# A change to a kernel

A Trainium2 kernel in raw Bass. Each change is traced through the code before it is run; then its result is given, and at the end why.

## The inputs

From the reference program:

~~~python
D_MODEL = 1024
BATCH = 1
SEQ = 512
DEPTH = 2
N_MIXERS = 2
N_NSA_LAYERS = (DEPTH + 1) // 2
N_FOX_LAYERS = DEPTH // 2
HEAD_DIM = 64
N_HEADS = D_MODEL // HEAD_DIM
HQ = N_HEADS * HEAD_DIM
NSA_GROUPS = 4
NSA_REP = N_HEADS // NSA_GROUPS
NSA_KV = NSA_GROUPS * HEAD_DIM
CMP_LEN = 32
CMP_STRIDE = 16
SEL_LEN = 64
N_SEL = 16
WINDOW = 512
PHI_HIDDEN = 256
Q_CHUNK = 64
N_BRANCH = 3
NSA_PROJ = HQ + 6 * NSA_KV + N_BRANCH * N_HEADS
FORCE_SCORE = 1e4
FOX_BLOCK = 128
FOX_PROJ = 3 * HQ + N_HEADS
D_FF = 2816
CONV_WIDTH = 3
ROPE_THETA = 10000.0
ALPHA = (2 * DEPTH) ** 0.25
BETA = (8 * DEPTH) ** -0.25
LN_EPS = 1e-5
kernel_name = "nsa_fox_interleaved_deepnorm_convffn"
_drawn_inputs = setup_inputs
def setup_inputs(seed: int = 0) -> dict:
    key = jax.random.key(seed)
    ks = jax.random.split(key, 24)
    nrm = jax.random.normal
    f32 = jnp.float32
    NA, NF = N_NSA_LAYERS, N_FOX_LAYERS
    return {
        "x": nrm(ks[0], (BATCH, SEQ, D_MODEL), f32),
        "nsa_w_in": nrm(ks[1], (NA, D_MODEL, NSA_PROJ), f32) * D_MODEL ** -0.5,
        "nsa_b_gate": nrm(ks[2], (NA, N_BRANCH * N_HEADS), f32) * 0.1,
        "nsa_pe": nrm(ks[3], (NA, CMP_LEN, HEAD_DIM), f32) * 0.1,
        "nsa_phik_w1": nrm(ks[4], (NA, CMP_LEN * HEAD_DIM, PHI_HIDDEN), f32) * (CMP_LEN * HEAD_DIM) ** -0.5,
        "nsa_phik_b1": nrm(ks[5], (NA, PHI_HIDDEN), f32) * 0.02,
        "nsa_phik_w2": nrm(ks[6], (NA, PHI_HIDDEN, HEAD_DIM), f32) * PHI_HIDDEN ** -0.5,
        "nsa_phiv_w1": nrm(ks[7], (NA, CMP_LEN * HEAD_DIM, PHI_HIDDEN), f32) * (CMP_LEN * HEAD_DIM) ** -0.5,
        "nsa_phiv_b1": nrm(ks[8], (NA, PHI_HIDDEN), f32) * 0.02,
        "nsa_phiv_w2": nrm(ks[9], (NA, PHI_HIDDEN, HEAD_DIM), f32) * PHI_HIDDEN ** -0.5,
        "nsa_w_o": nrm(ks[10], (NA, HQ, D_MODEL), f32) * HQ ** -0.5 * BETA,
        "fox_w_in": nrm(ks[11], (NF, D_MODEL, FOX_PROJ), f32) * D_MODEL ** -0.5,
        "fox_b_f": jax.random.uniform(ks[12], (NF, N_HEADS), f32, 1.0, 5.0),
        "fox_w_o": nrm(ks[13], (NF, HQ, D_MODEL), f32) * HQ ** -0.5 * BETA,
        "ffn_w_up": nrm(ks[14], (DEPTH, D_MODEL, 2 * D_FF), f32) * D_MODEL ** -0.5,
        "ffn_conv_w": nrm(ks[15], (DEPTH, CONV_WIDTH, 2 * D_FF), f32) * CONV_WIDTH ** -0.5,
        "ffn_conv_b": nrm(ks[16], (DEPTH, 2 * D_FF), f32) * 0.02,
        "ffn_w_down": nrm(ks[17], (DEPTH, D_FF, D_MODEL), f32) * D_FF ** -0.5 * BETA,
        "ln1_g": 1.0 + nrm(ks[18], (DEPTH, D_MODEL), f32) * 0.02,
        "ln1_b": nrm(ks[19], (DEPTH, D_MODEL), f32) * 0.02,
        "ln2_g": 1.0 + nrm(ks[20], (DEPTH, D_MODEL), f32) * 0.02,
        "ln2_b": nrm(ks[21], (DEPTH, D_MODEL), f32) * 0.02,
    }
def setup_inputs(seed=0):
    import zlib
    import numpy as np
    out = dict(_drawn_inputs(seed))
    spreads = {}
    factors = {'nsa_b_gate': 8.0,
     'nsa_pe': 5.609,
     'nsa_phik_w1': 2.995,
     'nsa_phik_b1': 58.251,
     'nsa_phik_w2': 2.926,
     'nsa_phiv_b1': 8.0,
     'ffn_conv_b': 6.115}
    for name, (base, spread) in spreads.items():
        noise = np.random.default_rng([zlib.crc32(name.encode()), seed]).standard_normal(out[name].shape)
        drawn = base * np.exp(spread * noise) if base else spread * noise
        out[name] = __import__('jax').numpy.asarray(drawn.astype(out[name].dtype))
    for name, factor in factors.items():
        out[name] = (out[name] * factor).astype(out[name].dtype)
    return out
~~~

## The kernel

This version passes the check below. Parts that the changes do not touch are left out, as marked.

~~~python
from contextlib import ExitStack
import concourse.bass as bass
from concourse import mybir
F32 = mybir.dt.float32
F32R = mybir.dt.float32r
BF16 = mybir.dt.bfloat16
ALU = mybir.AluOpType
ACT = mybir.ActivationFunctionType
AX = mybir.AxisListType
P = 128
D, SEQ, DEPTH = 1024, 512, 2
HD = 64
HEADS = D // HD
GROUPS, REP = 4, 4
# ... lines 15 to 20 left out
KB = D // P
QT = SEQ // P
# ... lines 23 to 25 left out
SCALE = HD ** -0.5
# ... lines 27 to 33 left out
C_FOX = C_DN0 + 3 * KB
# ... lines 35 to 39 left out
NSA_UNITS = HEADS * QT * 2
FOX_UNITS = HEADS * QT
NSA_ITEMS = 4 * GROUPS
NSHIFT = 5
# ... lines 44 to 49 stand in the diff
            return ctx.enter_context(nc.sbuf_tensor(name, shape, dt))
        def sem(name):
            return ctx.enter_context(nc.semaphore(name))
        xh = sb("xh", [P, KB, SEQ], F32R)
        xl = sb("xl", [P, KB, SEQ], F32R)
        raw = sb("raw", [P, R, KB, P])
        wh = sb("wh", [P, R, KB, P], F32R)
# ... lines 57 to 71 left out
        eps = sb("eps", [P, 1])
# ... lines 73 to 75 left out
        vcd = sb("vcd", [NCMP, GROUPS, HD])
        ghid = sb("ghid", [P, 2, GROUPS * NCMP])
        w2k = sb("w2k", [P, 2, HD])
        w2v = sb("w2v", [P, 2, HD])
        negmax = sb("negmax", [P, 4])
        psumrow = sb("psumrow", [P, 4])
        rinv = sb("rinv", [P, 4])
# ... lines 83 to 88 stand in the diff
            for n, phase in enumerate(phases):
                stay = ctx if n == len(phases) - 1 else ExitStack()
# ... lines 91 to 94 left out
        (prob, pth, ptl), (cstack,), (z,) = overlay(
            [("prob", [P, 4, SEQ], F32), ("pth", [P, 2, SEQ], F32R), ("ptl", [P, 2, SEQ], F32R)],
            [("cstack", [P, 4, SEQ], F32R)],
            [("z", [P, KB, SEQ], F32)])
# ... lines 99 to 107 stand in the diff
             ("kc2", [P, GROUPS, SEQ], F32), ("kp", [P, LP, GROUPS * NCMP], F32),
             ("wg_raw", [P, KB, NG], F32), ("wg_h", [P, KB, NG], F32R), ("wg_l", [P, KB, NG], F32R)],
            [("oh", [P, KB, SEQ], F32R), ("ol", [P, KB, SEQ], F32R)] + parities(nsa_state)
            + [("cosT", [P, SEQ], F32), ("sinT", [P, SEQ], F32)],
            [("oh2", [P, KB, SEQ], F32R), ("ol2", [P, KB, SEQ], F32R)] + parities(fox_state)
            + [("wf_raw", [P, KB, HEADS], F32), ("wf_h", [P, KB, HEADS], F32R), ("wf_l", [P, KB, HEADS], F32R),
               ("fz", [P, SEQ], F32), ("fe", [P, SEQ], F32), ("fone", [P, SEQ], F32), ("fcum", [P, SEQ], F32)],
            [("onat", [P, QT, D], F32)],
# ... lines 116 to 126 stand in the diff
        ua, ub, ga, gf = (work[:, n * SEQ:(n + 1) * SEQ] for n in range(4))
        zsum = work[:, 4 * SEQ:5 * SEQ]
        sq = work[:, 0:2 * SEQ].rearrange("p (a s) -> p a s", a=2)
        sqsum, shift = (work[:, n * SEQ:(n + 1) * SEQ] for n in (2, 3))
        rstd, std, var, delta = work[:, 0:SEQ], sqsum, shift, zsum
        BP, BX, BS, BT, BO = 0, 1, 2, 4, 6
# ... lines 133 to 135 left out
        s_wh = sem("w_hi")
        s_wl = sem("w_lo")
        s_wu = sem("w_used")
# ... lines 139 to 142 left out
        s_xn = [sem(f"x_landed{n}") for n in range(QT)]
# ... lines 144 to 158 left out
        s_r1 = sem("rope_cos")
        s_r2 = sem("rope_sin")
# ... lines 161 to 167 stand in the diff
        s_ri = sem("sum_inverse")
        s_pr = sem("probs")
# ... lines 170 to 217 left out
        s_sub = sem("centred_dve")
        s_subp = sem("centred_pool")
# ... lines 220 to 230 left out
        def _(sp):
# ... lines 232 to 307 left out
            sp.wait_ge(s_wu, C_FOX)
            sp.dma_start(wf_raw[:, :, :], w_fox[:, 3 * D:3 * D + HEADS].rearrange("(k p) c -> p k c", p=P)).then_inc(s_ld[6], 16)
# ... lines 310 to 316 left out
            def load_rows(pair, par, used):
                if used is not None:
                    sp.wait_ge(s_sc, used)
                sp.dma_start(biasq[par][2:4, :, :].bitcast(F32), t["cum"][0:2, bass.ds(2 * pair, 2), :]).then_inc(s_bl[par], 16)
                sp.dma_start(biask[par][0:2, :, :].bitcast(F32), t["cum"][2:4, bass.ds(2 * pair, 2), :]).then_inc(s_bl[par], 16)
# ... lines 322 to 331 left out
            for n in range(2 * QT):
                m, half = n % QT, n // QT
                sp.wait_ge((s_yc, s_yd)[m % 2], n // 2 + 1)
                sp.dma_start(out[0, m * P:(m + 1) * P, half * 512:(half + 1) * 512],
                             onat[:, m, half * 512:(half + 1) * 512]).then_inc(s_out, 16)
            sp.wait_ge(s_out, 16 * 2 * QT)
        @block.gpsimd
        def _(pool):
            def lo(c, slot, nk=KB):
                pool.wait_ge(s_wh, c + 1)
                nc.gpsimd.tensor_tensor(wl[:, slot, 0:nk, :], raw[:, slot, 0:nk, :],
                                        wh[:, slot, 0:nk, :].bitcast(F32), ALU.subtract).then_inc(s_wl, 1)
# ... lines 344 to 353 left out
            def rope_pool(g, k):
                n, par = 4 * g + k, g % 2
                rn = n - (n + 2) // 4
# ... lines 357 to 359 left out
                if n:
                    pool.wait_ge(s_pl, n)
                nc.gpsimd.tensor_tensor(rot1, tmpf if k == 0 else qf[par][:, k - 2, :], cosT[:, :], ALU.mult).then_inc(s_r1, 1)
                pool.wait_ge(s_r1, rn + 1)
                pool.wait_ge(s_r2, rn + 1)
# ... lines 365 to 375 stand in the diff
                if final:
                    return
                for k in XL_POOL:
                    pool.wait_ge(s_y, 8 * n + k + 1)
                    nc.gpsimd.tensor_tensor(xl[:, k, :], z[:, k, :], xh[:, k, :].bitcast(F32), ALU.subtract).then_inc(s_xp, 1)
# ... lines 381 to 400 left out
        def _(act):
# ... lines 402 to 407 left out
            def hi(c, slot, nk=KB, n=None):
                act.wait_ge(s_raw[slot], 16 * (landed(c) if n is None else n))
                if not isinstance(c, int) or c >= R:
                    act.wait_ge(s_wu, c - (R - 1))
                nc.scalar.activation(wh[:, slot, 0:nk, :], raw[:, slot, 0:nk, :], ACT.Copy).then_inc(s_wh, 1)
# ... lines 413 to 416 left out
            for k in range(KB):
                act.wait_ge(s_xt, k + 1)
                nc.scalar.activation(xh[:, k, :], ps[:, k, :], ACT.Copy).then_inc(s_xh, 1)
# ... lines 420 to 425 left out
            nc.scalar.activation(wg_h[:, :, :], wg_raw[:, :, :], ACT.Copy).then_inc(s_gw, 1)
            def cmp_source(c):
                act.wait_ge(s_wu, c + 1)
# ... lines 429 to 448 left out
            nc.scalar.activation(gate[:, :, :], gate[:, :, :], ACT.Exp, scale=-1.0).then_inc(s_ge, 1)
# ... lines 450 to 456 left out
            nc.scalar.activation(kcd[HD:P, :], ps[0:HD, 3, 0:GROUPS * NCMP], ACT.Copy).then_inc(s_cmpr, 1)
            def item_copy(g, k):
                n = 4 * g + k
                act.wait_ge(s_wu, 4 + n + 1)
                if n and k < 2:
                    act.wait_ge(s_pl, n)
                if g >= 2:
                    act.wait_ge(s_pv, 32 * (g - 1))
                if k < 2:
                    nc.scalar.activation(tmpf, ps[:, BP, :], ACT.Copy).then_inc(s_pf, 1)
                else:
                    nc.scalar.activation(qf[g % 2][:, k - 2, :], ps[:, BP, :], ACT.Copy, scale=SCALE).then_inc(s_pf, 1)
            def item_hi(g, k):
                n, par = 4 * g + k, g % 2
                if k == 1:
                    act.wait_ge(s_px, n + 1)
# ... lines 473 to 485 stand in the diff
                    act.wait_ge(s_pt, u - 3)
                i = loc[1]
                n = (i + 1) * P
                nc.scalar.activation(prob[:, loc[0] % 4, 0:n], ps[:, BS + loc[0] % 2, 0:n], ACT.Exp,
                                     bias=negmax[:, loc[0] % 4:loc[0] % 4 + 1],
                                     accum_out=psumrow[:, loc[0] % 4:loc[0] % 4 + 1]).then_inc(s_ex, 1)
            def unit_hi(u, loc):
# ... lines 493 to 496 left out
                nc.scalar.activation(pth[:, loc[0] % 2, 0:n], ps[:, BT + loc[0] % 2, 0:n], ACT.Copy).then_inc(s_pth, 1)
            def head_hi(u_end, par, half, pair, oh=oh):
                act.wait_ge(s_pv, u_end)
                nc.scalar.activation(oh[half * HD:(half + 1) * HD, pair, :] if isinstance(pair, int) else
                                     oh[half * HD:(half + 1) * HD, bass.ds(pair, 1), :].rearrange("p a s -> p (a s)"),
                                     ps[0:HD, BO + par, :], ACT.Copy).then_inc(s_oh, 1)
            def cmp_exp(H):
                act.wait_ge(s_cdf, H + 1)
                nc.scalar.activation(csm[:, :, :], csm[:, :, :], ACT.Exp).then_inc(s_ce, 1)
# ... lines 506 to 509 left out
            item_copy(0, 1)
            hi(8, 8 % R)
# ... lines 512 to 518 stand in the diff
            cmp_exp(0)
            item_copy(0, 3)
            for g in range(GROUPS):
                for v in range(32):
                    u, w = 32 * g + v, v % 8
                    item = (g, 3) if v < 8 else (g + 1, v // 8 - 1)
                    turned = v < 8 or g < GROUPS - 1
                    for x in ([0, 1, 2] if u == 0 else [v + 2]):
                        uu = 32 * g + x
                        if uu < NSA_UNITS:
                            unit_exp(uu, (uu, uu % 8 // 2))
# ... lines 530 to 536 stand in the diff
                    if w == 0:
                        act.wait_ge(s_ct, u // 8 + 1)
                        nc.scalar.activation(pct[0:NCMP, u // 8 % 2, :], ps[0:NCMP, BX, :], ACT.Copy).then_inc(s_cc, 1)
                    if w == 1 and u > 8:
                        head_hi(u - 1, (u // 8 - 1) % 2, (u // 8 - 1) % 2, (u // 8 - 1) // 2)
                    if turned and w == (2 if item[1] == 1 else 3):
                        item_hi(*item)
                    if g < GROUPS - 1 and w == 4:
# ... lines 545 to 553 stand in the diff
                    act.wait_ge(s_acc, 6 * n + max(k - 2, 1))
                nc.scalar.activation(sq[:, k % 2, :], z[:, k, :], ACT.Square).then_inc(s_sq, 1)
            def out_act(c0, n):
# ... lines 557 to 569 left out
            def ln_act(n, final):
                g0 = (n // 2) * 8 + (0 if n % 2 == 0 else 32)
                act.wait_ge(s_m2, 3 * n + 3)
                nc.scalar.activation(delta, ps[:, B_DELTA, :], ACT.Copy).then_inc(s_dl, 1)
                nc.scalar.activation(var, ps[:, B_DELTA, :], ACT.Square).then_inc(s_d2, 1)
                act.wait_ge(s_vr, n + 1)
                nc.scalar.activation(std, var, ACT.Sqrt, bias=eps[:, 0:1]).then_inc(s_std, 1)
                if n == 1:
                    act.wait_ge(s_ld[6], 64)
                    nc.scalar.activation(wf_h[:, :, :], wf_raw[:, :, :], ACT.Copy).then_inc(s_fw, 1)
                for k in range(KB):
                    if final and k in (3, 6):
                        continue
                    act.wait_ge(s_nrm, 8 * n + k + 1)
                    scale, bias = vecs[:, g0 + k:g0 + k + 1], vecs[:, g0 + 16 + k:g0 + 17 + k]
                    if final:
# ... lines 586 to 591 stand in the diff
                    jj = FB * l + j
                    if step:
                        hi_at(ca, 2, i, step)
                    act.wait_ge(s_wu, c + 1)
# ... lines 596 to 601 left out
                    nc.scalar.activation(ga, ua, ACT.Gelu_apprx_tanh).then_inc(s_gelu, 1)
                    hi_at(ca, 3, i, step)
                    act.wait_ge(s_wu, c + 2)
# ... lines 605 to 607 left out
                    nc.scalar.activation(gh[:, bass.ds(j, 1), :].rearrange("p a s -> p (a s)"), gf, ACT.Copy).then_inc(s_gh, 1)
# ... lines 609 to 637 left out
                square(n, 7)
            out_act(C_WO0, 0)
# ... lines 640 to 657 stand in the diff
                act.wait_ge(s_wu, c + 1)
                act.wait_ge(s_pl, n_lo)
                nc.scalar.activation(tmpf, ps[:, bank, :], ACT.Copy).then_inc(s_pf, 1)
            fox_value_copy(C_FOX + 2, NSA_ITEMS, BT + 1)
            act.wait_ge(s_px, NSA_ITEMS + 1)
            nc.scalar.activation(fvh[0][:, :, :], ps[:, BX, :].rearrange("p (m c) -> p m c", m=QT), ACT.Copy).then_inc(s_ph, 1)
            def fox_value_hi(par, nv, used):
                act.wait_ge(s_px, nv)
                act.wait_ge(s_pv, used)
                nc.scalar.activation(fvh[par][:, :, :], ps[:, BX, :].rearrange("p (m c) -> p m c", m=QT), ACT.Copy).then_inc(s_ph, 1)
            def fox_stages(pair, p0, i, step, first=False, more=True):
                par = p0 % 2
                U = NSA_UNITS + 8 * pair
                for v in range(8):
                    if more or v + 2 < 8:
                        unit_exp(U + v + 2, (v + 2, (v + 2) % 4))
                    if more and v == 7:
                        fox_value_copy(C_FOX + 3 * (pair + 1) + 2, NSA_ITEMS + 3 * (pair + 1))
                    unit_hi(U + v, (v, v % 4))
                    if v == 0 and not first:
                        fox_value_hi(par, NSA_ITEMS + pair + 1, U - 8)
                    if v == 1 and not first:
# ... lines 680 to 691 stand in the diff
            unit_exp(NSA_UNITS, (0, 0))
            unit_exp(NSA_UNITS + 1, (1, 1))
# ... lines 694 to 697 left out
            fox_stages(7, 7, 0, 0, more=False)
# ... lines 699 to 703 left out
            for half in range(2):
                for m in range(0, QT, 2):
                    act.wait_ge(s_yt, 4 * half + m + 1)
                    nc.scalar.activation(onat[:, m, half * 512:(half + 1) * 512], ps[:, 2 * m + half, :], ACT.Copy).then_inc(s_yc, 1)
        @block.tensor
        def _(pe):
            def mm3(o, ah, al, bh, bl, start, stop):
                nc.tensor.matmul(o, ah, bh, start=start, stop=False)
                nc.tensor.matmul(o, ah, bl, start=False, stop=False)
                return nc.tensor.matmul(o, al, bh, start=False, stop=stop)
# ... lines 714 to 720 left out
            def chunk(c, slot, bank, srch, srcl, k0=0, nk=KB, first=True, final=True):
# ... lines 722 to 725 left out
                last.then_inc(s_wu, 1)
            def kstep(c, slot, k, bank=BP):
# ... lines 728 to 730 left out
                if k == KB - 1:
                    last.then_inc(s_wu, 1)
            def x_fresh(n, k):
                if n == 0:
                    pe.wait_ge(s_x, k + 1)
                elif k in XL_DVE:
                    pe.wait_ge(s_x, KB + len(XL_DVE) * (n - 1) + XL_DVE.index(k) + 1)
                else:
                    pe.wait_ge(s_xp, len(XL_POOL) * (n - 1) + XL_POOL.index(k) + 1)
# ... lines 740 to 807 left out
            pe.wait_ge(s_pl, 1)
# ... lines 809 to 811 left out
            pe.wait_ge(s_pl, 2)
            item_turn(0, 2)
            def mask(bank, i, stop=True):
                return nc.tensor.matmul(ps[:, bank, i * P:(i + 1) * P], identb[:, :], causalb[:, :], start=False, stop=stop)
# ... lines 816 to 833 stand in the diff
                rows = slice(h % 2 * HD, h % 2 * HD + HD)
                n = min(H + 3, NSA_ITEMS) - 1
                if n % 4 == 1:
                    pe.wait_ge(s_pl, n + 1)
# ... lines 838 to 864 left out
            def nsa_pv(u):
                g, v = u // 32, u % 32
                h, i, br = v // 8, v % 8 // 2, v % 2
# ... lines 868 to 925 left out
            def out_pe(c0, heads, n, oh, ol):
                pe.wait_ge(s_ol, heads - 2)
                pe.wait_ge(s_ld[2], 16)
                for j in range(KB):
# ... lines 930 to 933 left out
                    for k in range(KB):
# ... lines 935 to 937 left out
                        if k == KB - 1:
                            last.then_inc(s_wu, 1)
                        ln_step(n, j, k)
                ln_pe(n)
            def ffn_pe(l, c_up, c_dn, fresh, n):
# ... lines 943 to 948 left out
                last.then_inc(s_wu, 2)
# ... lines 950 to 954 left out
                def down(j, bank, i=0, first=False):
                    if not first:
                        pe.wait_ge(s_z1, 8 * n + j + i - 1)
                    for r in range(3):
# ... lines 959 to 962 left out
                        for k in range(DN_BLOCKS[r]):
                            kk = 8 * r + k
                            last = mm3(ps[:, bank, :], wh[:, c % R, k, :], wl[:, c % R, k, :], gh[:, kk, :], gl[:, kk, :], kk == 0, kk == FB - 1)
                            if k == DN_BLOCKS[r] - 1:
                                last.then_inc(s_wu, 1)
# ... lines 968 to 979 left out
            for k in range(KB):
# ... lines 981 to 984 left out
                kstep(C_FOX, C_FOX % R, k)
                kstep(C_FOX + 1, (C_FOX + 1) % R, k, BX)
            def value_turn(n):
                pe.wait_ge(s_pf, n)
                for m in range(QT):
                    last = nc.tensor.transpose(ps[:, BX, m * P:(m + 1) * P], tmpf[:, m * P:(m + 1) * P], ident[:, :])
# ... lines 991 to 1007 stand in the diff
                h, i = v // 4, v % 4
                if i == 0:
                    pe.wait_ge(s_ol, HEADS + 2 * pair + h - 1)
                if v == 0:
                    pe.wait_ge(s_pl, NSA_ITEMS + 3 * pair + 3)
                cs = slice(h * HD, (h + 1) * HD)
                pv(u, (v, i), BO + h, fvh[par][:, :, cs], fvl[par][:, :, cs], True, True)
            def fox_stages(pair, par, rows_next, first=False, more=True):
                U = NSA_UNITS + 8 * pair
                for v in range(8):
# ... lines 1018 to 1021 left out
                    if more:
                        for s in range(*FOX_STEPS[v]):
# ... lines 1024 to 1026 left out
                            if k == 0 and r:
                                pe.wait_ge(s_pl, NSA_ITEMS + 3 * (pair + 1) + r - 1)
                            if k == 0 and not r:
                                pe.wait_ge(s_pf, NSA_ITEMS + pair + 1)
# ... lines 1031 to 1037 stand in the diff
                    elif not first:
                        fox_pv(U - 1, 7, 1 - par, pair - 1)
            pe.wait_ge(s_pl, NSA_ITEMS + 1)
            for k in range(KB):
                kstep(C_FOX + 3, C_FOX % R, k)
# ... lines 1043 to 1062 left out
        def _(dve):
            nc.vector.memset(eps[:, :], EPS).then_inc(s_cst, 1)
            dve.wait_ge(s_ld[0], 16)
            nc.vector.tensor_copy(identb[:, :], ident[:, :]).then_inc(s_cst, 1)
            for k in range(KB):
                dve.wait_ge(s_xh, k + 1)
                nc.vector.tensor_tensor(xl[:, k, :], ps[:, k, :], xh[:, k, :].bitcast(F32), ALU.subtract).then_inc(s_x, 1)
            dve.wait_ge(s_gw, 1)
            nc.vector.tensor_tensor(wg_l[:, :, :], wg_raw[:, :, :], wg_h[:, :, :].bitcast(F32), ALU.subtract).then_inc(s_gw, 1)
# ... lines 1072 to 1083 left out
            nc.vector.tensor_tensor(gate[:, :, :], ps[:, 5, 0:QT * NG].rearrange("p (m n) -> p m n", m=QT),
                                    bgate[:, :].unsqueeze(1).to_broadcast([P, QT, NG]), ALU.add).then_inc(s_ge, 1)
# ... lines 1086 to 1102 left out
            def item_dve(g, k):
                n, par = 4 * g + k, g % 2
                dve.wait_ge(s_px, n + 1)
                if k == 1:
                    dve.wait_ge(s_ph, n + 1)
                    nc.vector.tensor_tensor(vl[par][:, :, :], ps[:, BX, :].rearrange("p (m c) -> p m c", m=QT), vh[par][:, :, :].bitcast(F32),
                                            ALU.subtract).then_inc(s_pl, 1)
                    return
                rn = n - (n + 2) // 4
                if rn:
                    dve.wait_ge(s_r3, rn)
                nc.vector.tensor_tensor(rot2, ps[:, BX, :], sinT[:, :], ALU.mult).then_inc(s_r2, 1)
# ... lines 1115 to 1134 left out
            def head_lo(count, par, half, pair, oh=oh, ol=ol):
                dve.wait_ge(s_oh, count)
                rows = slice(half * HD, (half + 1) * HD)
# ... lines 1138 to 1165 left out
            def cmp_scale(H):
                dve.wait_ge(s_cg, H + 1)
                nc.vector.tensor_tensor(csm[:, :, :], csm[:, :, :], cstat[:, 3, :].unsqueeze(2).to_broadcast([P, QT, NCMP]),
                                        ALU.mult).then_inc(s_cp, 1)
# ... lines 1170 to 1178 left out
            for g in range(GROUPS):
                for v in range(32):
                    u, w = 32 * g + v, v % 8
                    H = u // 8
                    item = (g, 3) if v < 8 else (g + 1, v // 8 - 1)
# ... lines 1184 to 1217 left out
            def statistics(n, whole):
                dve.wait_ge(s_shift, n + 1)
                for k in range(KB):
# ... lines 1221 to 1227 left out
                    nc.vector.tensor_tensor(z[:, k, :], z[:, k, :], shift, ALU.subtract).then_inc(s_cent, 1)
            def out_dve(c0, n):
                def from_x(j):
                    nc.vector.tensor_scalar(z[:, j, :], xl[:, j, :].bitcast(F32), ALPHA, None, ALU.mult).then_inc(s_za, 1)
                    dve.wait_ge(s_za, 4 * n + j + 1)
                    nc.vector.scalar_tensor_tensor(out=z[:, j, :], in0=xh[:, j, :].bitcast(F32), scalar=ALPHA, in1=z[:, j, :],
                                                   op0=ALU.mult, op1=ALU.add).then_inc(s_zb, 1)
                def whole(j):
                    dve.wait_ge(s_wu, c0 + j + 1)
# ... lines 1237 to 1248 left out
            def ln_dve(n, final):
                g0 = (n // 2) * 8 + (0 if n % 2 == 0 else 32)
                def less_delta(k):
                    dve.wait_ge(s_sq, 8 * n + k + 1)
# ... lines 1253 to 1264 stand in the diff
                def affine(k):
                    nc.vector.tensor_scalar(z[:, k, :], z[:, k, :], vecs[:, g0 + k:g0 + k + 1], vecs[:, g0 + 16 + k:g0 + 17 + k],
# ... lines 1267 to 1282 stand in the diff
                            affine(k - 1)
                        continue
# ... lines 1285 to 1287 left out
                    if k - 2 in XL_DVE:
                        dve.wait_ge(s_y, 8 * n + k - 1)
                        nc.vector.tensor_tensor(xl[:, k - 2, :], z[:, k - 2, :], xh[:, k - 2, :].bitcast(F32), ALU.subtract).then_inc(s_x, 1)
            def ffn_dve(l, c_up, c_dn, n):
                def taps(buf, j, blk, bank, c2):
                    dve.wait_ge(s_c0, c2 + 1)
                    nc.vector.scalar_tensor_tensor(out=buf[:, 1:SEQ], in0=ps[:, bank, 0:SEQ - 1], scalar=conv[:, l, 1, bass.ds(blk, 1)],
                                                   in1=buf[:, 1:SEQ], op0=ALU.mult, op1=ALU.add).then_inc(s_c1, 1)
                    dve.wait_ge(s_c1, c2 + 1)
                    nc.vector.scalar_tensor_tensor(out=buf[:, 2:SEQ], in0=ps[:, bank, 0:SEQ - 2], scalar=conv[:, l, 0, bass.ds(blk, 1)],
                                                   in1=buf[:, 2:SEQ], op0=ALU.mult, op1=ALU.add).then_inc(s_c2, 1)
                def pair(j, bank):
# ... lines 1300 to 1304 left out
                    nc.vector.tensor_tensor(gf, ga, ub, ALU.mult).then_inc(s_g, 1)
                    dve.wait_ge(s_gh, jj + 1)
                    sel = lambda a: a[:, bass.ds(j, 1), :].rearrange("p a s -> p (a s)")
                    nc.vector.tensor_tensor(sel(gl), gf, sel(gh).bitcast(F32), ALU.subtract).then_inc(s_gl, 1)
# ... lines 1309 to 1312 left out
                def whole(j, bank):
                    dve.wait_ge(s_wu, c_dn + 3 * j + 3)
                    nc.vector.scalar_tensor_tensor(out=z[:, j, :], in0=z[:, j, :], scalar=ALPHA, in1=ps[:, bank, :],
                                                   op0=ALU.mult, op1=ALU.add).then_inc(s_z1, 1)
                for j in range(NSHIFT):
# ... lines 1318 to 1320 left out
                statistics(n, lambda j: whole(j, B_DOWN + j % 2))
            out_dve(C_WO0, 0)
# ... lines 1323 to 1335 stand in the diff
            hs = slice(0, HEADS)
            dve.wait_ge(s_fp, 1)
            nc.vector.tensor_scalar(fz[hs, :], ps[hs, BT, :], bf[:, 0:1], None, ALU.add).then_inc(s_fd, 1)
            dve.wait_ge(s_fa, 2)
            nc.vector.tensor_scalar(fe[hs, :], fe[hs, :], 1.0, None, ALU.add).then_inc(s_fd, 1)
            fox_lo(0, 0, NSA_ITEMS)
            dve.wait_ge(s_fa, 3)
            dve.wait_ge(s_fd, 2)
            nc.vector.scalar_tensor_tensor(out=fz[hs, :], in0=fz[hs, :], scalar=0.0, in1=fe[hs, :], op0=ALU.min, op1=ALU.subtract).then_inc(s_fd, 1)
            dve.wait_ge(s_fd, 3)
            dve.wait_ge(s_fm, 1)
            nc.vector.tensor_tensor_scan(fcum[hs, :], fone[hs, :], fz[hs, :], 0.0, ALU.mult, ALU.add).then_inc(s_fd, 1)
            fox_lo(0, 1, NSA_ITEMS + 1)
            dve.wait_ge(s_fa, 4)
            dve.wait_ge(s_fd, 4)
            nc.vector.tensor_tensor(cstack[hs, 1, :], fcum[hs, :], cstack[hs, 0, :].bitcast(F32), ALU.subtract).then_inc(s_fd, 1)
# ... lines 1352 to 1357 stand in the diff
            unit_scale(NSA_UNITS, (0, 0), False)
            def fox_stages(pair, par, first=False, more=True):
                U = NSA_UNITS + 8 * pair
                for v in range(8):
                    if more or v + 2 < 8:
                        unit_max(U + v + 2, (v + 2, (v + 2) % 4))
                    if more or v + 1 < 8:
                        unit_scale(U + v + 1, (v + 1, (v + 1) % 4), False)
                    if v == 1 and not first:
# ... lines 1367 to 1372 stand in the diff
                    if v == 5:
                        head_lo(HEADS + 2 * pair + 1, 0, 0, pair, oh2, ol2)
# ... lines 1375 to 1384 left out
            for half in range(2):
                for m in range(1, QT, 2):
                    dve.wait_ge(s_yt, 4 * half + m + 1)
                    nc.vector.tensor_copy(onat[:, m, half * 512:(half + 1) * 512], ps[:, 2 * m + half, :]).then_inc(s_yd, 1)
# ... lines 1389 to 1426 left out
~~~

## The check

Each version is built for the chip and then run in the instruction-level simulator with its race detector on. The run must end, and the outputs must be finite and agree with the reference within bounds. A version can fail by a data race, a semaphore race, a deadlock, NaN or inf, wrong values, a read of memory that it has not written, or a refusal by the build. The simulator fills memory that was never written with NaN and refuses most reads of bytes that still belong to an earlier tile. The race detector takes semaphore waits and drains, with what follows from them, as order. Queue order serves between TensorE's matmuls and transposes, except in the row-tile case below; on another engine it does not order a compute instruction's write after an earlier compute instruction's read, whatever the distance. It also counts as data races, when nothing orders them, two engines on one PSUM bank and 32-partition quadrant, reads included; two matmuls from different row tiles of one tiling mode into one bank and quadrant; and two Pool instructions in which different Q7 cores both read or both write the same 16 partitions, the cores being counted from each operand's start partition. A wait on an engine's compute instruction covers its earlier compute instructions. Most reads of SBUF or PSUM bytes last written under another tensor's name are refused, padding included.

## Change 1, to the kernel above

~~~diff
--- before.py
+++ after.py
@@ -44,6 +44,8 @@
 FOX_STEPS = [(0, 4), (4, 8), (8, 11), (11, 14), (14, 16), (16, 18), (18, 21), (21, 24)]
 XL_DVE = (4, 7)
 XL_POOL = tuple(k for k in range(KB) if k not in XL_DVE)
+LESS_DVE = (0, 6, 7)
+LESS_POOL = tuple(k for k in range(KB) if k not in LESS_DVE)
 def build_trunk(nc, t, out):
     with ExitStack() as ctx:
         def sb(name, shape, dt=F32):
@@ -83,6 +85,7 @@
         csm = sb("csm", [P, QT, NCMP])
         cstat = sb("cstat", [P, 4, QT])
         bf = sb("bf", [HEADS, 1])
+        table = sb("table", [P, 1])
         ps = ctx.enter_context(nc.psum_tensor("ps", [P, 8, 512], F32))
         def overlay(*phases):
             made = []
@@ -99,9 +102,8 @@
         def parities(names):
             return [(f"{name}{p}", shape, dt) for p in range(2) for name, shape, dt in names]
         o_parts = [("oh{}", [P, KB, SEQ], F32R), ("ol{}", [P, KB, SEQ], F32R)]
-        nsa_state = [("qh", [P, 2, SEQ], F32R), ("ql", [P, 2, SEQ], F32R), ("ka", [P, 2, SEQ], F32R),
-                     ("kb", [P, 2, SEQ], F32R), ("vh", [P, QT, P], F32R), ("vl", [P, QT, P], F32R), ("qf", [P, 2, SEQ], F32)]
-        fox_state = [("fqh", [P, SEQ], F32R), ("fql", [P, SEQ], F32R), ("fkh", [P, SEQ], F32R), ("fkl", [P, SEQ], F32R),
+        nsa_state = [("qs", [P, REP, SEQ], F32R), ("ks", [P, 2, SEQ], F32R), ("kw", [P, 2, SEQ], F32R), ("vh", [P, QT, P], F32R), ("vl", [P, QT, P], F32R), ("qf", [P, 2, SEQ], F32)]
+        fox_state = [("fqs", [P, 2, SEQ], F32R), ("fkd", [P, 2, 2, SEQ], F32R),
                      ("fvh", [P, QT, P], F32R), ("fvl", [P, QT, P], F32R), ("biasq", [P, 2, SEQ], F32R), ("biask", [P, 2, SEQ], F32R)]
         prologue, nsa, fox, (onat,), (gh, gl) = overlay(
             [("w1k", [P, LP, PHI], F32), ("w1v", [P, LP, PHI], F32), ("parity0", [P, 12 * SEQ], F32),
@@ -116,11 +118,12 @@
             [("gh", [P, FB, SEQ], F32R), ("gl", [P, FB, SEQ], F32R)])
         w1k, w1v, _, kc2, kp, wg_raw, wg_h, wg_l = prologue
         oh, ol = nsa[0:2]
-        qh, ql, ka, kb, vh, vl, qf = ([nsa[2 + n], nsa[9 + n]] for n in range(7))
-        cosT, sinT = nsa[16:18]
+        qs, ks, kw, vh, vl, qf = ([nsa[2 + n], nsa[8 + n]] for n in range(6))
+        cosT, sinT = nsa[14:16]
         oh2, ol2 = fox[0:2]
-        fqh, fql, fkh, fkl, fvh, fvl, biasq, biask = ([fox[2 + n], fox[10 + n]] for n in range(8))
-        wf_raw, wf_h, wf_l, fz, fe, fone, fcum = fox[18:25]
+        fqs, fkd, fvh, fvl, biasq, biask = ([fox[2 + n], fox[8 + n]] for n in range(6))
+        wf_raw, wf_h, wf_l, fz, fe, fone, fcum = fox[14:21]
+        halves = (slice(0, HD), slice(HD, P))
         xnat = z[:, :, :].rearrange("p (m a) s -> p m (a s)", m=QT)
         tmpf, rot1, rot2 = (work[:, n * SEQ:(n + 1) * SEQ] for n in range(3))
         pct = work[:, 3 * SEQ:5 * SEQ].rearrange("p (a s) -> p a s", a=2)
@@ -161,7 +164,10 @@
         s_r3 = sem("rope_sum")
         s_ph = sem("proj_hi")
         s_pl = sem("proj_lo")
-        s_sw = [sem(f"keys_swapped{p}") for p in range(2)]
+        s_pll = sem("proj_lo_first_half")
+        s_phb = sem("odd_keys_hi")
+        s_plb = sem("odd_keys_lo")
+        s_sw = [sem(f"keys_doubled{p}") for p in range(2)]
         s_sc = sem("scores")
         s_nm = sem("neg_max")
         s_ex = sem("exps")
@@ -365,11 +371,14 @@
                 nc.gpsimd.tensor_tensor(rot1, rot1, rot2, ALU.add).then_inc(s_r3, 1)
                 pool.wait_ge(s_ph, n + 1)
                 pool.wait_ge(s_r3, rn + 1)
-                dh, dl = (ka[par][:, 0, :], ka[par][:, 1, :]) if k == 0 else (qh[par][:, k - 2, :], ql[par][:, k - 2, :])
-                nc.gpsimd.tensor_tensor(dl, rot1, dh.bitcast(F32), ALU.subtract).then_inc(s_pl, 1)
+                for h, rows in enumerate(halves):
+                    dh, dl = ((ks, kw)[h][par][rows, 0, :], (ks, kw)[h][par][rows, 1, :]) if k == 0 else \
+                        (qs[par][rows, 2 * (k - 2) + h, :], qs[par][halves[1 - h], 2 * (k - 2) + h, :])
+                    nc.gpsimd.tensor_tensor(dl, rot1[rows, :], dh.bitcast(F32), ALU.subtract).then_inc((s_pll, s_pl)[h], 1)
+                    pool.wait_ge((s_pll, s_pl)[h], (rn, n)[h] + 1)
             def ln_pool(n, final):
                 pool.wait_ge(s_dl, n + 1)
-                for k in range(NSHIFT, KB):
+                for k in LESS_POOL:
                     pool.wait_ge(s_cent, 8 * n + k + 1)
                     pool.wait_ge(s_sq, 8 * n + k + 1)
                     nc.gpsimd.tensor_tensor(z[:, k, :], z[:, k, :], delta, ALU.subtract).then_inc(s_subp, 1)
@@ -473,13 +482,15 @@
                     nc.scalar.activation(vh[par][:, :, :], ps[:, BX, :].rearrange("p (m c) -> p m c", m=QT), ACT.Copy).then_inc(s_ph, 1)
                 else:
                     act.wait_ge(s_r3, n - (n + 2) // 4 + 1)
-                    dst = ka[par][:, 0, :] if k == 0 else qh[par][:, k - 2, :]
-                    nc.scalar.activation(dst, rot1, ACT.Copy).then_inc(s_ph, 1)
-            def swap_keys(g):
+                    for h, rows in enumerate(halves):
+                        dst = (ks, kw)[h][par][rows, 0, :] if k == 0 else qs[par][rows, 2 * (k - 2) + h, :]
+                        last = nc.scalar.activation(dst, rot1[rows, :], ACT.Copy)
+                    last.then_inc(s_ph, 1)
+            def double_keys(g):
                 par = g % 2
                 act.wait_ge(s_pl, 4 * g + 1)
-                act.dma_start(kb[par][0:HD, :, :].bitcast(F32), ka[par][HD:P, :, :].bitcast(F32)).then_inc(s_sw[par], 16)
-                act.dma_start(kb[par][HD:P, :, :].bitcast(F32), ka[par][0:HD, :, :].bitcast(F32)).then_inc(s_sw[par], 16)
+                act.dma_start(ks[par][HD:P, :, :].bitcast(F32), ks[par][0:HD, :, :].bitcast(F32)).then_inc(s_sw[par], 16)
+                act.dma_start(kw[par][0:HD, :, :].bitcast(F32), kw[par][HD:P, :, :].bitcast(F32)).then_inc(s_sw[par], 16)
             def unit_exp(u, loc):
                 act.wait_ge(s_nm, u + 1)
                 if not isinstance(u, int) or u >= 4:
@@ -512,7 +523,7 @@
             act.wait_ge(s_cmpo, 2)
             nc.scalar.activation(vcd[:, :, :], ps[0:NCMP, 4, 0:GROUPS * HD].rearrange("p (g d) -> p g d", g=GROUPS), ACT.Copy).then_inc(s_cmpr, 1)
             item_hi(0, 1)
-            swap_keys(0)
+            double_keys(0)
             item_copy(0, 2)
             hi(9, 9 % R)
             item_hi(0, 2)
@@ -530,7 +541,7 @@
                     if w == 6 and u + 2 < NSA_UNITS:
                         cmp_exp(u // 8 + 1)
                     if w == 5 and turned and item[1] == 0:
-                        swap_keys(item[0])
+                        double_keys(item[0])
                     if g < GROUPS - 1 and w == 7:
                         item_copy(g + 1, v // 8)
                     unit_hi(u, (u, w // 2))
@@ -545,9 +556,12 @@
                         c = 4 + 4 * (g + 1) + v // 8
                         hi(c + 2, (c + 2) % R)
             head_hi(NSA_UNITS, 1, 1, KB - 1)
+            def load_table(func):
+                nc.scalar.activation(table[:, :], eps[:, :], func)
             def shift_act(n):
                 act.wait_ge(s_m1, n + 1)
                 nc.scalar.activation(shift, ps[:, B_SHIFT, :], ACT.Copy, scale=KB / NSHIFT).then_inc(s_shift, 1)
+                load_table(ACT.Sqrt)
             def square(n, k):
                 act.wait_ge(s_cent, 8 * n + k + 1)
                 if k >= 2:
@@ -586,6 +600,8 @@
                         nc.scalar.activation(z[:, k, :], z[:, k, :], ACT.Identity, scale=scale, bias=bias).then_inc(s_ya, 1)
                     else:
                         nc.scalar.activation(xh[:, k, :], z[:, k, :], ACT.Identity, scale=scale, bias=bias).then_inc(s_xh, 1)
+                if not final:
+                    load_table(ACT.Exp if n == 1 else ACT.Gelu_apprx_tanh)
             def ffn_act(l, c_up, c_dn, n):
                 def pair(j, ca, i=0, step=0):
                     c = ca + step * i
@@ -640,18 +656,28 @@
             ln_act(0, False)
             ffn_act(0, C_UP0, C_DN0, 1)
             ln_act(1, False)
+            def fox_q_hi(c, par):
+                act.wait_ge(s_wu, c + 1)
+                for h, rows in enumerate(halves):
+                    last = nc.scalar.activation(fqs[par][rows, h, :], ps[rows, BP, :], ACT.Copy, scale=SCALE)
+                last.then_inc(s_ph, 1)
+            def fox_k_hi(c, par, h):
+                act.wait_ge(s_wu, c + 1)
+                for rows in halves:
+                    last = nc.scalar.activation(fkd[par][rows, h, 0, :], ps[halves[h], BX, :], ACT.Copy)
+                last.then_inc((s_ph, s_phb)[h], 1)
             act.wait_ge(s_fd, 1)
             nc.scalar.activation(fe[0:HEADS, :], fz[0:HEADS, :], ACT.Abs).then_inc(s_fa, 1)
             act.wait_ge(s_fa, 1)
             nc.scalar.activation(fe[0:HEADS, :], fe[0:HEADS, :], ACT.Exp, scale=-1.0).then_inc(s_fa, 1)
-            act.wait_ge(s_wu, C_FOX + 1)
-            nc.scalar.activation(fqh[0][:, :], ps[:, BP, :], ACT.Copy, scale=SCALE).then_inc(s_ph, 1)
+            fox_q_hi(C_FOX, 0)
             act.wait_ge(s_fd, 2)
             nc.scalar.activation(fe[0:HEADS, :], fe[0:HEADS, :], ACT.Ln).then_inc(s_fa, 1)
-            act.wait_ge(s_wu, C_FOX + 2)
-            nc.scalar.activation(fkh[0][:, :], ps[:, BX, :], ACT.Copy).then_inc(s_ph, 1)
+            fox_k_hi(C_FOX + 1, 0, 0)
             act.wait_ge(s_fd, 4)
             nc.scalar.activation(cstack[0:HEADS, 0, :], fcum[0:HEADS, :], ACT.Copy).then_inc(s_fa, 1)
+            fox_k_hi(C_FOX + 1, 0, 1)
+            load_table(ACT.Exp)
             hi_at(C_FOX, 3)
             hi_at(C_FOX, 4)
             def fox_value_copy(c, n_lo, bank=BP):
@@ -680,12 +706,12 @@
                         head_hi(U, 1, 1, pair - 1, oh2)
                     if v == 5:
                         head_hi(U + 4, 0, 0, pair, oh2)
-                    if more and v in (1, 4):
-                        r = v // 4
-                        act.wait_ge(s_wu, C_FOX + 3 * (pair + 1) + r + 1)
+                    if more and v in (1, 4, 6):
                         act.wait_ge(s_sc, U)
-                        nc.scalar.activation(fqh[1 - par][:, :] if r == 0 else fkh[1 - par][:, :], ps[:, (BP, BX)[r], :], ACT.Copy,
-                                             scale=SCALE if r == 0 else 1.0).then_inc(s_ph, 1)
+                    if more and v == 1:
+                        fox_q_hi(C_FOX + 3 * (pair + 1), 1 - par)
+                    if more and v in (4, 6):
+                        fox_k_hi(C_FOX + 3 * (pair + 1) + 1, 1 - par, v // 2 - 2)
                     if more and v in (0, 2, 5):
                         hi_at(C_FOX, 3 * (p0 + 1) + (0, 2, 5).index(v) + 2, i, 3 * step)
             act.wait_ge(s_cd, 16)
@@ -816,18 +842,16 @@
             def nsa_scores(u):
                 g, v = u // 32, u % 32
                 h, i, br = v // 8, v % 8 // 2, v % 2
-                par, half = g % 2, h % 2
+                par = g % 2
                 if v % 8 == 0:
                     pe.wait_ge(s_pl, 4 * g + 3 + h // 2)
                     if h == 0:
                         pe.wait_ge(s_sw[par], 32 * (g // 2 + 1))
                 if u >= 2:
                     pe.wait_ge(s_ex, u - 1)
-                keys = (ka if half == br else kb)[par]
-                rows = slice(half * HD, (half + 1) * HD)
                 n, b = (i + 1) * P, BS + u % 2
-                mm3(ps[:, b, 0:n], qh[par][rows, h // 2, i * P:n], ql[par][rows, h // 2, i * P:n],
-                    keys[rows, 0, 0:n], keys[rows, 1, 0:n], True, False)
+                for part in range(2):
+                    nc.tensor.matmul(ps[:, b, 0:n], qs[par][:, h, i * P:n], (ks, kw)[br][par][:, part, 0:n], start=part == 0, stop=False)
                 mask(b, i).then_inc(s_sc, 1)
             def cmp_scores(H):
                 g, h = H // 4, H % 4
@@ -991,17 +1015,19 @@
                 last.then_inc(s_px, 1)
             for k in range(KB):
                 kstep(C_FOX + 2, (C_FOX + 2) % R, k, BT + 1)
-            pe.wait_ge(s_pl, NSA_ITEMS + 2)
+            pe.wait_ge(s_plb, 1)
             value_turn(NSA_ITEMS + 1)
             def fox_scores(u, v, par, pair, rows_landed):
                 h, i = v // 4, v % 4
                 if v == 0:
                     pe.wait_ge(s_pl, NSA_ITEMS + 3 * pair + 2)
                     pe.wait_ge(s_bl[par], rows_landed)
+                if v == 4:
+                    pe.wait_ge(s_plb, pair + 1)
                 pe.wait_ge(s_ex, u - 1)
-                rows = slice(h * HD, (h + 1) * HD)
                 n, b = (i + 1) * P, BS + v % 2
-                mm3(ps[:, b, 0:n], fqh[par][rows, i * P:n], fql[par][rows, i * P:n], fkh[par][rows, 0:n], fkl[par][rows, 0:n], True, False)
+                for part in range(2):
+                    nc.tensor.matmul(ps[:, b, 0:n], fqs[par][:, h, i * P:n], fkd[par][:, h, part, 0:n], start=part == 0, stop=False)
                 nc.tensor.matmul(ps[:, b, 0:n], biasq[par][0:4, h, i * P:n], biask[par][0:4, h, 0:n], start=False, stop=False)
                 mask(b, i).then_inc(s_sc, 1)
             def fox_pv(u, v, par, pair):
@@ -1031,7 +1057,7 @@
                             kstep(C_FOX + 3 * (pair + 1) + r, (C_FOX + r) % R, k, (BP, BX, BP)[r])
                     turn(U + v, (v, v % 4))
                     if v == 0 and not first:
-                        pe.wait_ge(s_pl, NSA_ITEMS + 3 * pair)
+                        pe.wait_ge(s_plb, pair + 1)
                         value_turn(NSA_ITEMS + pair + 1)
                     if v:
                         fox_pv(U + v - 1, v - 1, par, pair)
@@ -1253,12 +1279,10 @@
                     nc.vector.tensor_tensor(z[:, k, :], z[:, k, :], delta, ALU.subtract).then_inc(s_sub, 1)
                 dve.wait_ge(s_cent, 8 * (n + 1))
                 dve.wait_ge(s_dl, n + 1)
-                less_delta(0)
                 dve.wait_ge(s_d2, n + 1)
                 dve.wait_ge(s_e, n + 1)
                 nc.vector.tensor_tensor(var, ps[:, B_SQ, :], var, ALU.subtract).then_inc(s_vr, 1)
-                less_delta(1)
-                less_delta(2)
+                less_delta(0)
                 dve.wait_ge(s_std, n + 1)
                 nc.vector.reciprocal(rstd, std).then_inc(s_rstd, 1)
                 dve.wait_ge(s_rstd, n + 1)
@@ -1267,16 +1291,16 @@
                                             ALU.mult, ALU.add).then_inc(s_y, 1)
                 for k in range(KB + 2):
                     if k < KB:
-                        if k < NSHIFT:
-                            dve.wait_ge(s_sub, NSHIFT * n + k + 1)
+                        if k in LESS_DVE:
+                            dve.wait_ge(s_sub, len(LESS_DVE) * n + LESS_DVE.index(k) + 1)
                         else:
-                            dve.wait_ge(s_subp, (KB - NSHIFT) * n + k - NSHIFT + 1)
+                            dve.wait_ge(s_subp, len(LESS_POOL) * n + LESS_POOL.index(k) + 1)
                         nc.vector.tensor_tensor(z[:, k, :], z[:, k, :], rstd, ALU.mult).then_inc(s_nrm, 1)
                     if n == 1 and k == 0:
                         dve.wait_ge(s_fw, 1)
                         nc.vector.tensor_tensor(wf_l[:, :, :], wf_raw[:, :, :], wf_h[:, :, :].bitcast(F32), ALU.subtract).then_inc(s_fw, 1)
-                    if 3 <= k + 3 < NSHIFT:
-                        less_delta(k + 3)
+                    if k in (2, 3):
+                        less_delta(LESS_DVE[k - 1])
                     if final:
                         if k - 1 in (3, 6):
                             dve.wait_ge(s_nrm, 8 * n + k)
@@ -1323,13 +1347,20 @@
             ln_dve(0, False)
             ffn_dve(0, C_UP0, C_DN0, 1)
             ln_dve(1, False)
+            def fox_k_lo(par, h):
+                rows = halves[h]
+                for to in halves:
+                    last = nc.vector.tensor_tensor(fkd[par][to, h, 1, :], ps[rows, BX, :], fkd[par][rows, h, 0, :].bitcast(F32), ALU.subtract)
+                last.then_inc((s_pl, s_plb)[h], 1)
             def fox_lo(par, r, n):
                 dve.wait_ge(s_ph, n + 1)
                 if r == 0:
-                    nc.vector.scalar_tensor_tensor(out=fql[par][:, :], in0=ps[:, BP, :], scalar=SCALE, in1=fqh[par][:, :].bitcast(F32),
-                                                   op0=ALU.mult, op1=ALU.subtract).then_inc(s_pl, 1)
+                    for h, rows in enumerate(halves):
+                        last = nc.vector.scalar_tensor_tensor(out=fqs[par][halves[1 - h], h, :], in0=ps[rows, BP, :], scalar=SCALE,
+                                                              in1=fqs[par][rows, h, :].bitcast(F32), op0=ALU.mult, op1=ALU.subtract)
+                    last.then_inc(s_pl, 1)
                 elif r == 1:
-                    nc.vector.tensor_tensor(fkl[par][:, :], ps[:, BX, :], fkh[par][:, :].bitcast(F32), ALU.subtract).then_inc(s_pl, 1)
+                    fox_k_lo(par, 0)
                 else:
                     nc.vector.tensor_tensor(fvl[par][:, :, :], ps[:, BX, :].rearrange("p (m c) -> p m c", m=QT), fvh[par][:, :, :].bitcast(F32),
                                             ALU.subtract).then_inc(s_pl, 1)
@@ -1352,6 +1383,8 @@
             nc.vector.tensor_scalar(cstack[hs, 2, :], cstack[hs, 0, :].bitcast(F32), -1.0, None, ALU.mult).then_inc(s_fd, 1)
             dve.wait_ge(s_fd, 5)
             nc.vector.tensor_scalar(cstack[hs, 3, :], cstack[hs, 1, :].bitcast(F32), -1.0, None, ALU.mult).then_inc(s_fd, 1)
+            dve.wait_ge(s_phb, 1)
+            fox_k_lo(0, 1)
             fox_lo(0, 2, NSA_ITEMS + 2)
             unit_max(NSA_UNITS, (0, 0))
             unit_max(NSA_UNITS + 1, (1, 1))
@@ -1367,6 +1400,9 @@
                         fox_lo(par, 2, NSA_ITEMS + 3 * pair + 2)
                     if more and v in (2, 5):
                         fox_lo(1 - par, v // 4, NSA_ITEMS + 3 * (pair + 1) + v // 4)
+                    if more and v == 7:
+                        dve.wait_ge(s_phb, pair + 2)
+                        fox_k_lo(1 - par, 1)
                     unit_lo(U + v, (v, v % 4))
                     if v == 1 and not first:
                         head_lo(HEADS + 2 * pair, 1, 1, pair - 1, oh2, ol2)
~~~

### Trace

**Step 1. Hunks in order.**
- LESS_DVE = (0,6,7), LESS_POOL = (1..5): split of the LayerNorm delta subtraction.
- New `table` [P,1].
- States renamed: `qs`, `ks`, `kw`; `fqs`, `fkd`; overlay indices 2..7, 8..13, then 14 on.
- New semaphores `s_pll`, `s_phb`, `s_plb`.
- rope_pool: two half-partition subtractions with Pool waits. ln_pool: loop over LESS_POOL.
- item_hi: two ACT writes. `swap_keys` becomes `double_keys`.
- `load_table`, called in shift_act, at the end of ln_act, and in the fox prologue.
- ACT fox_q_hi and fox_k_hi; stages v = 1, 4, 6.
- PE nsa_scores and fox_scores: two matmuls with K = 128; waits on `s_plb`.
- DVE ln order; fox_k_lo; fox_lo; an added v = 7 step.

**Step 2. Overlay and space.** Old nsa_state is 2+2+2+2+1+1+2 = 12 SEQ rows; new is 4+2+2+1+1+2 = 12, still matching `parity0` of 12*SEQ. With six names, parity 0 is nsa[2..7], parity 1 is nsa[8..13], and cosT, sinT are 14, 15. The fox state goes from 10 to 2+4+1+1+2+2 = 12 rows; wf_raw is fox[14] and fcum fox[20], so `fox[14:21]` fits. The fox phase is 16+24+4 = 44 rows (88 KiB) plus wf 1.5 KiB = 89.5 KiB. gh and gl already took 2*22 rows = 88 KiB, so growth is about 1.5 KiB. R follows from `kstep(C_FOX + 3, C_FOX % R, k)`: R = 3, so raw, wh and wl take 36 KiB, xh/xl 32, z 16, work 10. That is about 184 KiB plus small tensors; the Trainium skill (SBUF page) gives about 208 usable. Not near the limit.

**Step 3. Do shifted fox tensors meet live gl bytes?** The fox parities already lay inside gl (from row 22) before the change. fqs and fkd are first written after chunk C_FOX, which follows the last down projection and ln 1. The guards of the biasq/biask fills are left out; those tensors were in gl's range before and still are.

**Step 4. NSA algebra.** Head 2*(k-2)+h has hi in halves[h] and lo in the other half. ks holds the same key in both halves, part 0 hi and part 1 lo. Two matmuls give (qh+ql)·kh and (qh+ql)·kl: the three old products and the tiny ql·kl. Branch mapping: old half 0, br 0 read ka rows 0:64, now ks; half 0, br 1 read kb rows 0:64, copied from ka rows 64:128, now kw. h = 3 uses `qs[par][:, 3, ...]`, from k = 3, h = 1. Values agree.

**Step 5. Pool halves.** Could differing Q7 cores touch the same partitions unordered? With k = 2, h = 0 reads 0:64 and writes 64:128, so core 0 writes partition 64, where a full-width instruction uses core 4. Before it stands `pool.wait_ge(s_r3, rn + 1)`, which covers every earlier Pool instruction. After h = 0 comes the wait on `s_pll` at rn+1: n=0 gives 1, n=2 gives 2, n=3 gives 3, n=4 gives 4, n=15 gives 15-4+1 = 12, and three rope items a group over four groups give 12. After h = 1 it waits `s_pl` at n+1. Can the DVE meet that wait instead? Its increment belongs to k = 1; at n = 2 Pool already waited `s_pl` ≥ 2, and the DVE's next is item 5, whose `item_copy` needs `s_pl` ≥ 5. No. The two inputs share a start partition and all operands are in SBUF.

**Step 6. Doubling DMAs and reuse.** `double_keys` waits `s_pl` 4g+1, raised by Pool's h = 1 after its `s_pll` wait; Pool waited `s_ph`, which covers both ACT writes. Source and destination halves are disjoint. PE waits `s_sw` 32*(g//2+1), two DMAs of 16 each. For group 2, item_copy waits `s_pv` 32, so all readers of parity 0 are finished; Pool's lo follows through `s_ph`.

**Step 7. fox prologue.** fox_q_hi brings `s_ph` to 17; fox_k_hi h=0 brings 18; h=1 brings `s_phb` to 1. DVE: q lo (`s_pl` 17), k lo h=0 (18), then `s_phb` 1 and k lo h=1 (`s_plb` 1). While DVE reads BX rows 0:64, ACT may read BX rows 64:128. Is that a bank conflict? They are quadrants 0-1 against 2-3, and the Trainium skill (PSUM page) states that different quadrants of one bank may be accessed together. Same-half accesses are ordered by `s_ph` or `s_phb`. PE's value_turn overwrites BX after `s_plb` 1, which covers DVE's earlier h=0 reads too. ACT needs `s_fd` 4 before h=1; DVE reaches it using `s_fp`, `s_fa` up to 3, `s_fm` and `s_ph` 17, all earlier. No cycle.

**Step 8. A middle stage, pair = 3.** PE steps: r=0 at v 0-1, r=1 at v 2-4, r=2 at v 5-7. ACT v=1 waits C_FOX+13, v=4 and v=6 wait C_FOX+14, and all wait `s_sc` U, so pair 2's scores, readers of fqs/fkd[1-par], are done. DVE v=2 gives q lo; PE's r=2 at v=5 needs `s_pl` 16+12+1, met. DVE v=5 gives k lo h=0; PE's score of the next pair at v=6 waits 16+12+2, met. DVE v=7 waits `s_phb` 5, raised by ACT v=6 as pair 4's fifth count, then `s_plb` 5. Next stage, PE v=0 waits `s_plb` 4+1 before value_turn; scores v=4 wait the same. The removed `s_pl` 16+3*pair wait is covered, as `s_plb` comes later on DVE. Last stage: more=False, no new increments; `s_plb` 8 stands for pair 7. ACT v=6 needs only DVE v≤6 products, so there is no cycle.

**Step 9. fox writes.** fox_lo q: out halves[1-h], in1 in halves[h], in0 PSUM at the same rows: one PSUM and one SBUF input, legal. fox_k_lo reads hi in rows halves[h], written by ACT in both halves before the increment. The whole of fkd and fqs is written before use. The K=128 matmuls start in row tile 0 at full height, so no row tiles of 64 remain here.

**Step 10. LayerNorm.** Pool raises `s_subp` five times per n: k=1 needs 5n+1, k=5 needs 5n+5. DVE raises `s_sub` three times: k=0 at 3n+1, 6 and 7 issued at loop k=2, 3 and awaited as 3n+2, 3n+3. Each subtraction waits its square. Do the removed less_delta(1), (2) drop a needed `s_sq` wait for rstd over sq? `s_std` follows all squares in ACT order, and `s_e` precedes var. Pool overwriting z early? `s_dl` follows `s_m2`, after the sums. Lines 1221-1227 are left out, but they precede `s_cent`/`s_m2` use.

**Step 11. load_table.** It reads eps, memset as DVE's first instruction; ACT has already waited on later DVE work through `s_m1` and `s_nm`. Repeated writes to `table` have ACT waits between them: shift to ln end by `s_nrm`, which follows `s_std`; ln 1 end to the fox prologue by `act.wait_ge(s_fa, 1)` on a later ACT instruction. Nobody reads `table`.

**Step 12. Weighing.** No fault was found. The riskiest access is Pool's partition-shifted lo write, closed by the waits on `s_r3`, `s_pll` and `s_pl` around it; next is BX shared by ACT and DVE, closed by the half split with `s_phb`. Remaining doubt lies in the left-out lines. The forecast is a pass.

Verdict before the run: it passes the check (chance of passing: 84 in 100).

### Result

The version passed the check.

## Why change 1 passed

A near version failed with a data race:

~~~text
RaceCondition: Serialization hazard (Pool instruction with Q7 core 0 reading SBUF partitions 64-79 then Pool instruction with Q7 core 4 reading SBUF partitions 64-79): the earlier instruction is Pool instruction #16 and engine Pool is only synchronized with Pool instructions through #14 when the current instruction issues; two Q7 cores both reading, or both writing, the same 16 SBUF partitions at the same time can corrupt data and hang the Pool engine (seen on trn2 hardware). Make the Pool engine wait for the earlier instruction's completion before it issues the current one.
Earlier instruction:
[cut]
~~~

From that version to this one:

~~~diff
--- before.py
+++ after.py
@@ -165,4 +165,5 @@
         s_ph = sem("proj_hi")
         s_pl = sem("proj_lo")
+        s_pll = sem("proj_lo_first_half")
         s_phb = sem("odd_keys_hi")
         s_plb = sem("odd_keys_lo")
@@ -374,6 +375,6 @@
                     dh, dl = ((ks, kw)[h][par][rows, 0, :], (ks, kw)[h][par][rows, 1, :]) if k == 0 else \
                         (qs[par][rows, 2 * (k - 2) + h, :], qs[par][halves[1 - h], 2 * (k - 2) + h, :])
-                    last = nc.gpsimd.tensor_tensor(dl, rot1[rows, :], dh.bitcast(F32), ALU.subtract)
-                last.then_inc(s_pl, 1)
+                    nc.gpsimd.tensor_tensor(dl, rot1[rows, :], dh.bitcast(F32), ALU.subtract).then_inc((s_pll, s_pl)[h], 1)
+                    pool.wait_ge((s_pll, s_pl)[h], (rn, n)[h] + 1)
             def ln_pool(n, final):
                 pool.wait_ge(s_dl, n + 1)
~~~

The easiest place to break is `rope_pool`, where one full-width subtraction became two on half the partitions. The checker counts Q7 cores from each operand's start partition. For a query item, the h = 0 subtraction reads `rot1[rows, :]` at partitions 0 to 63 and writes `dl` in `halves[1 - h]`, 64 to 127, with cores 0 to 3. The h = 1 subtraction starts its reads at partition 64, so core 0 reads 64-79. The next full-width Pool instruction reads 64-79 with core 4.

This version gives each half its own increment, `.then_inc((s_pll, s_pl)[h], 1)`, and follows it with `pool.wait_ge((s_pll, s_pl)[h], (rn, n)[h] + 1)`. Pool therefore issues nothing further until that half is complete.

The near version had only `last.then_inc(s_pl, 1)` and no Pool wait after either half. Its message fits: core 0 reading 64-79, then core 4 reading 64-79, with Pool synchronized only through #14 and the earlier instruction being #16. The likely pair is the h = 1 subtraction and the next full-width Pool instruction; the message's instruction text is cut. The wait after h = 1 closes that pair. The wait after h = 0 keeps the two halves apart, which no shown run tests alone. The rule comes from the check's text and the message, which calls the hazard real on trn2.

The trace in hindsight. The forecast was right. Step 5 decided it: it found that half-partition Pool operands shift the cores and closed this with the waits on `s_r3`, `s_pll` and `s_pl`. Its counts recompute: `s_pll` 1, 2, 3, 4 at n = 0, 2, 3, 4, and 12 at n = 15.

Step 5's account of the wait on `s_pl` also recounts: `pool.wait_ge(s_pl, n)` before the item gives `s_pl` ≥ 2 at n = 2, and `item_copy` for item 5 waits for `s_pl` ≥ 5.

Step 3 is loose where it says that the fox parities already lay inside gl: by step 2's row counts they start at row 16, so six rows lay in gh's range, while the bias tensors were in gl's range before and after. Steps 3 and 10 rest partly on left-out lines, as they say. The pass settles the doubts over `s_phb`, `s_plb` and the shared bank BX in the simulator.

To carry over. When a full-width Pool instruction is split into pieces that start at another partition, recount the Q7 cores from each operand's start, and check that a Pool wait or an explicit drain covers each piece before any Pool instruction in which different cores both read or both write the same 16 partitions, such as the next full-width Pool instruction.
